# A change to a kernel

A Trainium2 kernel in raw Bass. Each change is traced through the code before it is run; then its result is given, and at the end why.

## The inputs

From the reference program:

~~~python
D_MODEL = 2048
BATCH = 1
SEQ = 256
DEPTH = 1
CHUNK = 64
EPS = 1e-6
GLA_HEADS = 4
GLA_DK = 128
GLA_DV = 256
GLA_GATE_RANK = 16
GLA_GATE_TAU = 16.0
GDN_HEADS = 8
GDN_DK = 128
GDN_DV = 128
GDN_CONV = 4
MIX_WIDTH = GLA_HEADS * GLA_DV + GDN_HEADS * GDN_DV
GLA_QK = GLA_HEADS * GLA_DK
GLA_V = GLA_HEADS * GLA_DV
GDN_QK = GDN_HEADS * GDN_DK
GDN_V = GDN_HEADS * GDN_DV
SPLIT_SIZES = (GLA_QK, GLA_QK, GLA_V, GLA_GATE_RANK, GLA_V,
               GDN_QK, GDN_QK, GDN_V, GDN_HEADS, GDN_HEADS, GDN_V)
IN_COLS = sum(SPLIT_SIZES)
D_FF = ((8 * D_MODEL // 3 + 255) // 256) * 256
kernel_name = "hybrid_gla_gated_deltanet_block"
_drawn_inputs = setup_inputs
def setup_inputs(seed: int = 0) -> dict:
    key = jax.random.key(seed)
    ks = jax.random.split(key, 20)
    f32 = jnp.float32
    def nrm(k, shape, scale):
        return jax.random.normal(k, shape, f32) * scale
    def gain(k, n):
        return 1.0 + 0.02 * jax.random.normal(k, (n,), f32)
    dt = jnp.exp(jax.random.uniform(ks[9], (GDN_HEADS,), f32, np.log(1e-3), np.log(1e-1)))
    dt_bias = dt + jnp.log(-jnp.expm1(-dt))
    return {
        "x": jax.random.normal(ks[0], (BATCH, SEQ, D_MODEL), f32),
        "attn_norm_w": gain(ks[1], D_MODEL),
        "w_in": nrm(ks[2], (D_MODEL, IN_COLS), D_MODEL ** -0.5),
        "gla_gate_w2": nrm(ks[3], (GLA_GATE_RANK, GLA_QK), GLA_GATE_RANK ** -0.5),
        "gla_gate_b": nrm(ks[4], (GLA_QK,), 0.01),
        "gla_norm_w": gain(ks[5], GLA_DV),
        "gdn_conv_w": nrm(ks[6], (GDN_CONV, 2 * GDN_QK + GDN_V), GDN_CONV ** -0.5),
        "gdn_a_log": jnp.log(jax.random.uniform(ks[7], (GDN_HEADS,), f32, 1.0, 16.0)),
        "gdn_dt_bias": dt_bias,
        "gdn_norm_w": gain(ks[8], GDN_DV),
        "w_out": nrm(ks[10], (MIX_WIDTH, D_MODEL), MIX_WIDTH ** -0.5),
        "ffn_norm_w": gain(ks[11], D_MODEL),
        "w_gate": nrm(ks[12], (D_MODEL, D_FF), D_MODEL ** -0.5),
        "w_up": nrm(ks[13], (D_MODEL, D_FF), D_MODEL ** -0.5),
        "w_down": nrm(ks[14], (D_FF, D_MODEL), D_FF ** -0.5),
        "final_norm_w": gain(ks[15], D_MODEL),
    }
def setup_inputs(seed=0):
    import zlib
    import numpy as np
    out = dict(_drawn_inputs(seed))
    spreads = {}
    factors = {'gla_gate_b': 8.0,
     'gla_norm_w': 6.693,
     'gdn_norm_w': 7.032,
     'ffn_norm_w': 4.437,
     'final_norm_w': 2.746}
    for name, (base, spread) in spreads.items():
        noise = np.random.default_rng([zlib.crc32(name.encode()), seed]).standard_normal(out[name].shape)
        drawn = base * np.exp(spread * noise) if base else spread * noise
        out[name] = __import__('jax').numpy.asarray(drawn.astype(out[name].dtype))
    for name, factor in factors.items():
        out[name] = (out[name] * factor).astype(out[name].dtype)
    return out
~~~

## The kernel

This version passes the check below. Parts that the changes do not touch are left out, as marked.

~~~python
from contextlib import ExitStack
import concourse.bass as bass
from concourse import mybir
F32 = mybir.dt.float32
F32R = mybir.dt.float32r
ALU = mybir.AluOpType
ACT = mybir.ActivationFunctionType
AX_X = mybir.AxisListType.X
P = 128
T = 256
NB = T // P
D = 2048
KT = D // P
DFF = 5632
FT = DFF // P
EPS = 1e-6
DK = 128
GLA_HEADS, GDN_HEADS, RANK = 4, 8, 16
TAU = 16.0
TAPS = 4
BASE = 16
LOG_BASE = 4
LEVELS = 7 - LOG_BASE
BLOCKS = P // BASE
LOWER = BASE // 2
A_Q, A_K, A_V, A_LR, A_GATE = 0, 512, 1024, 2048, 2064
B_Q, B_K, B_V, B_A, B_Z = 3088, 4112, 5136, 6160, 6176
COLS = 256
UNIT = 1024
RING = 4
AHEAD = 2
PHASE_STEPS = 32
CONV_STEPS = (12, 16, 24)
POOL_STEPS = (4, 6, 8, 10)
IN_BLOCKS = [c for p in range(4) for c in (B_K + COLS * p, B_Q + COLS * p, B_V + COLS * p, B_Z + COLS * p)]
IN_BLOCKS += [c for g in range(2) for c in (A_Q + COLS * g, A_K + COLS * g, A_V + 512 * g, A_V + 512 * g + COLS)]
IN_BLOCKS += [A_GATE + COLS * h for h in range(GLA_HEADS)]
NBLK = len(IN_BLOCKS)
BLK_UNITS = KT * COLS // UNIT
NARROW = BLK_UNITS
U_OUT = 1 + NBLK * BLK_UNITS
OUT_UNITS = KT * 512 // UNIT
U_GU = U_OUT + 4 * OUT_UNITS
PAIRS = DFF // COLS
GU_UNITS = 2 * BLK_UNITS
U_DOWN = U_GU + PAIRS * GU_UNITS
DOWN_UNITS = FT * 512 // UNIT
U_END = U_DOWN + 4 * DOWN_UNITS
LAST = RING
ACT_COLS = 768
def unit_of(ph, s):
    return 16 * ph + s // 2 + (0 if ph == 0 and s < 8 else 1)
def used_after(b):
    return BLK_UNITS if b == 0 else 1 + BLK_UNITS * (b + 1)
def evicted_after(b):
    return 1 if b == 0 else b + 2
def pairs_of(i):
    b = BASE << i
    return [(slice(e, e + b), slice(e + b, e + 2 * b)) for e in range(0, P, 2 * b)]
OUT_ORDER = list(range(8, KT)) + list(range(8))
def hybrid_block(nc, x, attn_norm_w, w_in, gla_gate_w2, gla_gate_b, gla_norm_w, gdn_conv_w, gdn_a_log,
# ... lines 62 to 64 left out
    with ExitStack() as ctx:
        def sb(name, words, dt=F32, stack=ctx):
            return stack.enter_context(nc.sbuf_tensor(name, [P, words], dt))
        def sem(name):
            return ctx.enter_context(nc.semaphore(name))
        def cut(t, at, *shape):
            n = 1
            for s in shape:
                n *= s
            v = t[:, at:at + n]
            if len(shape) == 2:
                return v.rearrange("p (a b) -> p a b", a=shape[0])
            if len(shape) == 3:
                return v.rearrange("p (a b c) -> p a b c", a=shape[0], b=shape[1])
            return v
# ... lines 80 to 84 left out
        big = sb("big", NB * D)
# ... lines 86 to 105 left out
        after, upto = msum[:, 0, :].bitcast(F32), msum[:, 8, :].bitcast(F32)
        kqv = cut(big, 0, 6, T)
        convd = cut(big, 6 * T, 6, T)
        sumsq = cut(big, 12 * T, 4, T)
        sq_hi, sq_lo = cut(mhi_t, 0, 4, T), cut(mlo_t, 0, 4, T)
        g_up_hi, g_up_lo = cut(mhi_t, 4 * T, 4, P), cut(mlo_t, 4 * T, 4, P)
        gkd = big[:, 0:2048].rearrange("p (b l t) -> p b l t", b=2, l=8)
# ... lines 113 to 167 left out
        psd = [ctx.enter_context(nc.psum_tensor(f"psd{i}", [P, 512], F32)) for i in range(2)]
        psm = [ctx.enter_context(nc.psum_tensor(f"psm{i}", [P, 512], F32)) for i in range(6)]
# ... lines 170 to 186 left out
        ones_done = sem("ones_done")
        conv_step, silu_done, sq_done = sem("conv_step"), sem("silu_done"), sem("sq_done")
        sq_hi_done, sq_lo_done, sq_added = sem("sq_hi_done"), sem("sq_lo_done"), sem("sq_added")
        nsum_ps, ln_done, rn_done, kq_normed = sem("nsum_ps"), sem("ln_done"), sem("rn_done"), sem("kq_normed")
        gu_done, decay_ps, cumb_ps, gam_done, ecum_done = (sem("gu_done"), sem("decay_ps"), sem("cumb_ps"),
                                                           sem("gam_done"), sem("ecum_done"))
        bgam_done, vT_ps, kT_ps, kk_ps, qk_ps = sem("bgam_done"), sem("vT_ps"), sem("kT_ps"), sem("kk_ps"), sem("qk_ps")
        vtok_done, ktok_done, nmat_done, attn_done, qdec_done = (sem("vtok_done"), sem("ktok_done"), sem("nmat_done"),
                                                                 sem("attn_done"), sem("qdec_done"))
# ... lines 196 to 214 left out
        def slot(u):
            return u % RING
        def ring(t, u, k):
            s = slot(u) * UNIT
            return t[:, s:s + UNIT].rearrange("p (k c) -> p k c", k=k)
        @block.sync
        def _(sp):
            def load(u, src, n=None):
                n = u if n is None else n
                sp.wait_ge(lo_done, n - RING + 1)
                sp.dma_start(ring(raw, u, src.shape[1]), src).then_inc(raw_in[slot(u)], 16)
            def rows(w, k0, nk, c0, nc_):
                return w[k0 * P:(k0 + nk) * P, bass.ds(c0, nc_)].rearrange("(k p) c -> p k c", p=P)
            for b in range(NB):
                for h in range(2):
                    at = slice(h * D // 2, (h + 1) * D // 2)
                    sp.dma_start(resid[:, b, at], x_tok[:, b, at]).then_inc(x_in[2 * b + h], 16)
                if b == 0:
# ... lines 233 to 274 left out
        def _(pool):
            made = [0]
            def then(ins):
                made[0] += 1
                ins.then_inc(pool_seq, 1)
                pool.wait_ge(pool_seq, made[0])
            def keep(view, op, base, pattern, cm, fill=0.0):
                then(nc.gpsimd.affine_select(out=view, in_=view, compare_op=op, fill=fill, base=base,
                                             pattern=pattern, channel_multiplier=cm))
# ... lines 284 to 315 left out
            def gla_q(n):
                head, b = divmod(n, 2)
                g, h = divmod(head, 2)
                pool.wait_ge(gexp_done, 2 * n + 2)
                if n >= 2:
                    pool.wait_ge(score_ps, n - b)
                nc.gpsimd.tensor_tensor(gqd[:, b], gexp, gq[:, g, h:h + 1, b * P:(b + 1) * P].to_broadcast([P, 8, P]),
                                        ALU.mult).then_inc(gqd_done, 1)
            def split_lo(u):
                pool.wait_ge(hi_done, u + 1)
                pool.wait_ge(lo_done, u)
                at = slice(slot(u) * UNIT, (slot(u) + 1) * UNIT)
                nc.gpsimd.tensor_tensor(wlo[:, at], raw[:, at], whi[:, at].bitcast(F32), ALU.subtract).then_inc(lo_done, 1)
            for p in range(4):
                for s in POOL_STEPS:
# ... lines 331 to 339 left out
        def _(act):
            def split_hi(u, n=None):
                n = u if n is None else n
                if isinstance(n, int):
                    act.wait_ge(raw_in[slot(u)], 16 * (n // RING + 1) + (16 if slot(u) == 0 and n else 0))
                    if n >= RING:
                        act.wait_ge(unit_used, n - RING + 1)
                nc.scalar.activation(whi[:, slot(u) * UNIT:(slot(u) + 1) * UNIT],
                                     raw[:, slot(u) * UNIT:(slot(u) + 1) * UNIT], ACT.Copy).then_inc(hi_done, 1)
            def split_hi_at(u, rounds, units):
                act.wait_ge(raw_in[slot(u)], rounds * 16 + (16 * (u // RING + 1) + (16 if slot(u) == 0 else 0)))
                act.wait_ge(unit_used, units + (u - RING + 1))
                split_hi(u, units)
            def lnexp_tables():
                nc.scalar.preload_act_table_set("natural_log_exp_and_others")
            def copy(o, i, **kw):
                return nc.scalar.activation(o, i, ACT.Copy, **kw)
            def rsqrt(o, i, tmp, scale, bias, ln_sem, n, done):
                nc.scalar.activation(tmp, i, ACT.Ln, bias=bias, scale=scale).then_inc(ln_sem, 1)
                act.wait_ge(ln_sem, n)
                nc.scalar.activation(o, tmp, ACT.Exp, scale=-0.5).then_inc(done, 1)
            def rms_x(b):
                act.wait_ge(x_in[2 * b], 16)
                nc.scalar.activation(gv_t[:, 0:D // 2], resid[:, b, 0:D // 2], ACT.Square,
                                     accum_out=stat[:, 2 * b:2 * b + 1]).then_inc(ms_act, 1)
                act.wait_ge(ms_total, b + 1)
                act.wait_ge(cst_ready, 1)
                rsqrt(stat[:, 6 + b:7 + b], stat[:, 4 + b:5 + b], stat[:, 24 + b:25 + b], 1.0 / D, eps_c, ms_ln, b + 1,
                      rstd_done)
                act.wait_ge(rstd_done, b + 1)
                copy(resid[:, b, D // 2:], resid[:, b, D // 2:], scale=stat[:, 6 + b:7 + b]).then_inc(x_scaled1, 1)
            def stage_hT(n, g, w, ps):
                act.wait_ge(hT_ps, n + 1)
                if n >= 2:
                    act.wait_ge(hT_lo, n - 1)
                for k in range(4):
                    copy(stage[:, n % 2, k * P:(k + 1) * P], ps[:, k * P:(k + 1) * P],
                         scale=w[:, 4 * g + k:4 * g + k + 1]).then_inc(hT_staged, 1)
# ... lines 378 to 398 left out
                    copy(convin[:, 2 * j:2 * j + 2, TAPS - 1:], two).then_inc(evicted, 1)
                elif b < 16:
                    if b // 4:
                        act.wait_ge(omix_done, b // 4)
                    nc.scalar.activation(gz, two, ACT.Silu).then_inc(evicted, 1)
                elif b < 24:
                    g, j = divmod(b - 16, 4)
                    if j == 0:
                        copy(gq[:, g], two, scale=DK ** -0.5).then_inc(evicted, 1)
                    elif j == 1:
                        copy(gk[:, g], two).then_inc(evicted, 1)
                    else:
                        copy(gv[:, 2 * g + j - 2], two).then_inc(evicted, 1)
                else:
                    act.wait_ge(omix_done, 4 + b - 24)
                    nc.scalar.activation(gz, two, ACT.Silu).then_inc(evicted, 1)
                    lnexp_tables()
            def setup(s):
                if s == 11:
                    lnexp_tables()
                    act.wait_ge(tiny_in, 32)
                    nc.scalar.activation(expa, alog_b, ACT.Exp).then_inc(act_tiny, 1)
                    act.wait_ge(ab_done, 2)
                    nc.scalar.activation(tmp_a, ab[:, :, 0:8], ACT.Abs).then_inc(act_tiny, 1)
                    act.wait_ge(act_tiny, 2)
                    nc.scalar.activation(tmp_a, tmp_a, ACT.Exp, scale=-1.0).then_inc(act_tiny, 1)
                    nc.scalar.activation(tmp_b, ab[:, :, 8:16], ACT.Exp, scale=-1.0).then_inc(act_tiny, 1)
                    act.wait_ge(act_tiny, 4)
                    nc.scalar.activation(tmp_a, tmp_a, ACT.Ln, bias=ones[:, 0:1]).then_inc(act_tiny, 1)
                if s in (12, 13):
                    b = s - 12
                    act.wait_ge(logit_ps, b + 1)
                    if b:
                        act.wait_ge(loga_done, b)
                    nc.scalar.activation(gates, psm[1 + b][:, :], ACT.Abs).then_inc(lnexp, 1)
                    act.wait_ge(lnexp, 3 * b + 1)
                    nc.scalar.activation(gates2, gates, ACT.Exp, scale=-1.0).then_inc(lnexp, 1)
                    act.wait_ge(lnexp, 3 * b + 2)
                    nc.scalar.activation(gates, gates2, ACT.Ln, bias=ones[:, 0:1]).then_inc(lnexp, 1)
                if s == 16:
                    act.wait_ge(cum_ps, 1)
                    nc.scalar.activation(tiny[:, 64:96], psm[3][:, 0:32], ACT.Exp).then_inc(cum_exp, 1)
            def silu(p, s):
                j = s - 26
                act.wait_ge(conv_step, 24 * p + 8 * (j + 1))
                if p:
                    act.wait_ge(ks_ps, p)
                nc.scalar.activation(kqv[:, 2 * j:2 * j + 2, :], convd[:, 2 * j:2 * j + 2, :], ACT.Silu).then_inc(silu_done, 1)
                if j < 2:
                    act.wait_ge(silu_done, 3 * p + j + 1)
                    nc.scalar.activation(sq_hi[:, 2 * j:2 * j + 2, :], kqv[:, 2 * j:2 * j + 2, :], ACT.Square).then_inc(sq_hi_done, 1)
            def out_norm(n, ps, sum_ps, width, dv, s, s0, s1):
                if s == s0:
                    act.wait_ge(o_ps, n + 1)
                    if n:
                        act.wait_ge(on_done, n)
                    nc.scalar.activation(orms, ps, ACT.Square).then_inc(osq_done, 1)
                if s == s1:
                    act.wait_ge(osum_ps, n + 1)
                    o = orms.rearrange("p a t -> p (a t)")[:, 0:width]
                    rsqrt(o, sum_ps, o, 1.0 / dv, eps_c, oln_done, n + 1, orms_done)
            def gdn(p, s):
                n = p + 1
                if s == 1:
                    lnexp_tables()
                    act.wait_ge(nsum_ps, 2 * p + 1)
                    rsqrt(sumsq[:, 0:2], psm[0][:, :].rearrange("p (h t) -> p h t", h=2), sumsq[:, 0:2], 1.0, eps_c,
                          ln_done, 2 * p + 1, rn_done)
                    act.wait_ge(nsum_ps, 2 * p + 2)
                    rsqrt(sumsq[:, 2:4], psm[1][:, :].rearrange("p (h t) -> p h t", h=2), sumsq[:, 2:4], float(DK),
                          dk_eps_c, ln_done, 2 * p + 2, rn_done)
                if s == 2:
                    act.wait_ge(decay_ps, n)
                    act.wait_ge(cumb_ps, n)
                    nc.scalar.activation(gam, psm[4][:, :].rearrange("p (j t) -> p j t", j=4), ACT.Exp).then_inc(gam_done, 1)
                    nc.scalar.activation(ecum, psm[5][:, 0:T].rearrange("p (h t) -> p h t", h=2), ACT.Exp).then_inc(ecum_done, 1)
                if s == 3:
                    act.wait_ge(vT_ps, n)
                    copy(vtok, psm[2][:, :].rearrange("p (j t) -> p j t", j=4)).then_inc(vtok_done, 1)
                    act.wait_ge(kT_ps, n)
                    copy(ktok, psm[3][:, :].rearrange("p (j t) -> p j t", j=4)).then_inc(ktok_done, 1)
                if s == 13:
                    act.wait_ge(wT_ps, n)
                    copy(ylow, psm[2][:, :].rearrange("p (j t) -> p j t", j=4)).then_inc(y_done, 1)
                if 14 <= s < 20 and s % 2 == 0:
                    i = (s - 14) // 2
                    act.wait_ge(t1_ps, LEVELS * p + i + 1)
                    ps = psm[3][:, :].rearrange("p (j t) -> p j t", j=4)
                    if i == 0:
                        copy(t1, ps).then_inc(t1_done, 1)
                    else:
                        for even, odd in pairs_of(i):
                            ins = copy(t1[odd, :, even], ps[odd, :, even])
                        ins.then_inc(t1_done, 1)
                if s == 20:
                    act.wait_ge(z0_ps, n)
                    copy(z0, psm[0][:, 0:T].rearrange("p (h t) -> p h t", h=2)).then_inc(z0_done, 1)
                if s == 21:
                    act.wait_ge(s_ps, n)
                    copy(state, psm[1][:, 0:T].rearrange("p (h t) -> p h t", h=2)).then_inc(s_done, 1)
                if s == 23:
                    act.wait_ge(z1_ps, n)
                    copy(z1, psm[3][:, 0:T].rearrange("p (h t) -> p h t", h=2)).then_inc(z1_done, 1)
                out_norm(p, psm[4][:, :].rearrange("p (h t) -> p h t", h=2), psm[5][:, :], 512, DK, s, 24, 25)
                if s == 26:
                    act.wait_ge(omix_done, n)
                    copy(mhi[:, 8 + 2 * p:10 + 2 * p, :], omix).then_inc(mix_hi, 1)
# ... lines 506 to 526 left out
            def gate_hi(head):
                act.wait_ge(omix_done, 5 + head)
                copy(mhi[:, 2 * head:2 * head + 2, :], omix).then_inc(mix_hi, 1)
# ... lines 530 to 550 left out
            def chunk_tail(c):
                for b in range(NB):
                    act.wait_ge(res_add, 2 * c + b + 1)
                    if 2 * c + b:
                        act.wait_ge(ssq_done, 2 * c + b)
                    nc.scalar.activation(gz.rearrange("p a t -> p (a t)"), resid[:, b, 512 * c:512 * (c + 1)], ACT.Square,
                                         accum_out=stat[:, 8 + 4 * b + c:9 + 4 * b + c]).then_inc(ssq_done, 1)
            for c in range(4):
# ... lines 559 to 567 left out
            def gate_silu(n):
                act.wait_ge(g_scaled, n)
                nc.scalar.activation(fgate, fgate, ACT.Silu).then_inc(g_silu, 1)
# ... lines 571 to 596 left out
            def down_square(c, b):
                act.wait_ge(res_add, 8 + 2 * c + b + 1)
                act.wait_ge(ssq_done, 8 + 2 * c + b)
                nc.scalar.activation(fgate, resid[:, b, 512 * c:512 * (c + 1)], ACT.Square,
                                     accum_out=stat[:, 8 + 4 * b + c:9 + 4 * b + c]).then_inc(ssq_done, 1)
            for c in range(4):
# ... lines 603 to 621 left out
        def _(dve):
            def split_lo(u, n=None):
                n = u if n is None else n
                dve.wait_ge(hi_done, n + 1)
                at = slice(slot(u) * UNIT, (slot(u) + 1) * UNIT)
                nc.vector.tensor_tensor(wlo[:, at], raw[:, at], whi[:, at].bitcast(F32), ALU.subtract).then_inc(lo_done, 1)
            def rms_x(b):
                dve.wait_ge(x_in[2 * b + 1], 16)
                v = resid[:, b, D // 2:]
                nc.vector.tensor_tensor_reduce(gq_t[:, 0:D // 2], v, v, 1.0, 0.0, ALU.mult, ALU.add,
                                               stat[:, 2 * b + 1:2 * b + 2]).then_inc(ms_dve, 1)
                dve.wait_ge(ms_act, b + 1)
                dve.wait_ge(ms_dve, b + 1)
                nc.vector.tensor_tensor(stat[:, 4 + b:5 + b], stat[:, 2 * b:2 * b + 1], stat[:, 2 * b + 1:2 * b + 2],
                                        ALU.add).then_inc(ms_total, 1)
                dve.wait_ge(rstd_done, b + 1)
                nc.vector.tensor_scalar(resid[:, b, 0:D // 2], resid[:, b, 0:D // 2], stat[:, 6 + b:7 + b], None, ALU.mult)\
                    .then_inc(x_scaled0, 1)
            def split_hT(n):
                b, g = n % 2, n % 8 // 2
                k, at = slice(4 * g, 4 * g + 4), slice(b * P, (b + 1) * P)
                s = stage[:, n % 2, :].rearrange("p (k t) -> p k t", k=4)
                dve.wait_ge(hT_staged, 4 * n + 4)
                nc.vector.tensor_copy(hhi[:, k, at], s).then_inc(hT_hi, 1)
                dve.wait_ge(hT_hi, n + 1)
                nc.vector.tensor_tensor(hlo[:, k, at], s, hhi[:, k, at].bitcast(F32), ALU.subtract).then_inc(hT_lo, 1)
            rms_x(0)
            rms_x(1)
# ... lines 650 to 653 left out
            def setup(s):
                if s == 10:
                    dve.wait_ge(ab_ps, 1)
                    nc.vector.tensor_copy(ab, psm[0][:, 0:32].rearrange("p (b c) -> p b c", b=2)).then_inc(ab_done, 1)
                    dve.wait_ge(ab_done, 1)
                    dve.wait_ge(tiny_in, 32)
                    for b in range(NB):
                        ins = nc.vector.tensor_tensor(ab[:, b, 0:8], ab[:, b, 0:8], dtb_b, ALU.add)
                        if b:
                            ins.then_inc(ab_done, 1)
                if s in (12, 13):
                    b = s - 12
                    dve.wait_ge(lnexp, 3 * b + 3)
                    nc.vector.scalar_tensor_tensor(out=loga[:, b, :], in0=psm[1 + b][:, :], scalar=0.0, in1=gates,
                                                   op0=ALU.min, op1=ALU.subtract).then_inc(loga_done, 1)
                if s == 12:
                    dve.wait_ge(act_tiny, 5)
                    nc.vector.scalar_tensor_tensor(out=tmp_a, in0=ab[:, :, 0:8], scalar=0.0, in1=tmp_a,
                                                   op0=ALU.max, op1=ALU.add).then_inc(gdec_step, 1)
                    nc.vector.tensor_scalar(tmp_b, tmp_b, 1.0, None, ALU.add).then_inc(gdec_step, 1)
                    dve.wait_ge(gdec_step, 2)
                    for b in range(NB):
                        nc.vector.scalar_tensor_tensor(out=gdec[:, b, :], in0=tmp_a[:, b, :], scalar=-1.0, in1=expa,
                                                       op0=ALU.mult, op1=ALU.mult).then_inc(gdec_step, 1)
                    nc.vector.reciprocal(beta, tmp_b).then_inc(gdec_step, 1)
                if s == 14:
                    dve.wait_ge(msum_built, 1)
                    nc.vector.tensor_copy(msum, msum_in).then_inc(consts_ready, 1)
                    nc.vector.tensor_copy(ones_r[:, :], ones[:, :]).then_inc(ones_done, 1)
                if s == 15:
                    dve.wait_ge(gdec_step, 5)
                    nc.vector.tensor_copy(g_hi.bitcast(F32R), gdec).then_inc(gdec_step, 1)
                    dve.wait_ge(gdec_step, 6)
                    nc.vector.tensor_tensor(g_lo.bitcast(F32R), gdec, g_hi, ALU.subtract).then_inc(gdec_step, 1)
                if s == 16:
                    dve.wait_ge(loga_done, 2)
                    nc.vector.tensor_copy(loga_hi, loga).then_inc(loga_split, 1)
                    dve.wait_ge(loga_split, 1)
                    nc.vector.tensor_tensor(loga_lo, loga, loga_hi.bitcast(F32), ALU.subtract).then_inc(loga_split, 1)
                if s == 17:
                    dve.wait_ge(cum_exp, 1)
                    dve.wait_ge(gdec_step, 5)
                    nc.vector.tensor_tensor(bsuf, beta, esuf, ALU.mult).then_inc(tiny_done, 1)
                    nc.vector.tensor_scalar(necol, ecol, -1.0, None, ALU.mult).then_inc(tiny_done, 1)
                if s == 24:
                    dve.wait_ge(mask_ready, 1)
                    nc.vector.tensor_tensor(t1[:, 0, :], ident[:, :], block_neg, ALU.mult).then_inc(eye_step, 1)
                    dve.wait_ge(eye_step, 1)
                    nc.vector.tensor_reduce(eye_neg, t1[:, 0, :].rearrange("p (n c) -> p c n", n=BLOCKS), AX_X, ALU.add)\
                        .then_inc(eye_step, 1)
            def conv(p, j):
                dve.wait_ge(evicted, evicted_after(4 * p + j))
                if p == 0 and j == 0:
                    dve.wait_ge(pad_ready, 1)
                    dve.wait_ge(vec_done, 2)
                if p:
                    dve.wait_ge(silu_done, 3 * (p - 1) + j + 1)
                tile0 = {0: 8, 1: 0, 2: 16}[j] + 2 * p
                for tap in range(TAPS):
                    for h in range(2):
                        c = 24 * tap + tile0 + h
                        src = convin[:, 2 * j + h, tap:tap + T]
                        dst = convd[:, 2 * j + h, :]
                        if tap == 0:
                            ins = nc.vector.tensor_scalar(dst, src, conv_w[:, c:c + 1], None, ALU.mult)
                        else:
                            dve.wait_ge(conv_step, 24 * p + 8 * j + 2 * tap - 1 + h)
                            ins = nc.vector.scalar_tensor_tensor(out=dst, in0=src, scalar=conv_w[:, c:c + 1], in1=dst,
                                                                 op0=ALU.mult, op1=ALU.add)
                        ins.then_inc(conv_step, 1)
            def square(p, j):
                dve.wait_ge(silu_done, 3 * p + j + 1)
                if p:
                    dve.wait_ge(kq_normed, 2 * p)
                nc.vector.tensor_tensor(sumsq[:, 2 * j:2 * j + 2], kqv[:, 2 * j:2 * j + 2], kqv[:, 2 * j:2 * j + 2],
                                        ALU.mult).then_inc(sq_done, 1)
                dve.wait_ge(sq_done, 2 * p + j + 1)
                dve.wait_ge(sq_hi_done, 2 * p + j + 1)
                nc.vector.tensor_tensor(sq_lo[:, 2 * j:2 * j + 2], sumsq[:, 2 * j:2 * j + 2],
                                        sq_hi[:, 2 * j:2 * j + 2].bitcast(F32), ALU.subtract).then_inc(sq_lo_done, 1)
            def decays(p, part):
                if p == 0:
                    dve.wait_ge(gdec_step, 7)
                    dve.wait_ge(consts_ready, 1)
                if p:
                    dve.wait_ge(bgam_done, 4 * p)
                for j in range(4):
                    h, b = divmod(j, 2)
                    g = (g_hi, g_lo)[part][:, b, 2 * p + h:2 * p + h + 1]
                    nc.vector.tensor_scalar((g_up_hi, g_up_lo)[part][:, j, :], upto, g, None, ALU.mult).then_inc(gu_done, 1)
            base_steps = 2 + 4 * (BASE - 1)
            def gdn(p, s):
                n = p + 1
                if s in (1, 2):
                    j = s - 1
                    dve.wait_ge(rn_done, 2 * p + j + 1)
                    nc.vector.tensor_tensor(kqv[:, 2 * j:2 * j + 2], kqv[:, 2 * j:2 * j + 2], sumsq[:, 2 * j:2 * j + 2],
                                            ALU.mult).then_inc(kq_normed, 1)
                if s == 2:
                    dve.wait_ge(gam_done, n)
                    for j in range(4):
                        h, b = divmod(j, 2)
                        nc.vector.scalar_tensor_tensor(out=bgam[:, j, :], in0=gam[:, j, :],
                                                       scalar=beta[:, b, 2 * p + h:2 * p + h + 1], in1=upto,
                                                       op0=ALU.mult, op1=ALU.mult).then_inc(bgam_done, 1)
                if s == 3:
                    dve.wait_ge(bgam_done, 4 * n)
                    dve.wait_ge(kk_ps, n)
                    nc.vector.tensor_tensor(nmat, psm[0][:, :].rearrange("p (j t) -> p j t", j=4), bgam, ALU.mult)\
                        .then_inc(nmat_done, 1)
                    dve.wait_ge(nmat_done, n)
                    nc.vector.tensor_tensor(t1, nmat, block_neg.unsqueeze(1).to_broadcast([P, 4, P]), ALU.mult)\
                        .then_inc(base_step, 1)
                    dve.wait_ge(base_step, base_steps * p + 1)
                    nc.vector.tensor_reduce(base_n, t1.rearrange("p j (n c) -> p j c n", n=BLOCKS), AX_X, ALU.add)\
                        .then_inc(base_n_done, 1)
                    if p == 0:
                        dve.wait_ge(eye_step, 2)
                    nc.vector.tensor_copy(base_w, eye_neg.unsqueeze(1).to_broadcast([P, 4, BASE])).then_inc(base_step, 1)
                if s == 3:
                    dve.wait_ge(base_n_done, n)
                    for i in range(2):
                        cols = slice(LOWER * i, BASE)
                        nc.vector.tensor_tensor(sel[i], base_n[:, :, cols].unsqueeze(1).to_broadcast([P, LOWER, 4, BASE - LOWER * i]),
                                                eye_neg[:, LOWER * i:LOWER * (i + 1)].unsqueeze(2).unsqueeze(3)
                                                .to_broadcast([P, LOWER, 4, BASE - LOWER * i]), ALU.mult).then_inc(sel_done, 1)
                if 5 <= s < 12:
                    for r in range((s - 5) * 15 // 7, (s - 4) * 15 // 7):
                        i = r // LOWER
                        if r % LOWER == 0:
                            dve.wait_ge(rows_ps, 2 * p + i + 1)
                        row = psm[4 + i][:, 0:LOWER * 4 * (BASE - LOWER * i)].rearrange("p (s j t) -> p s j t", s=LOWER, j=4)
                        for j in range(4):
                            dve.wait_ge(base_step, base_steps * p + (4 * r + j - 1 if r else 2))
# ... lines 788 to 796 left out
                if s == 12:
# ... lines 798 to 800 left out
                    dve.wait_ge(ecum_done, n)
                    dve.wait_ge(kq_normed, 2 * n)
                    nc.vector.tensor_tensor(qdec, kqv[:, 2:4, P:T], ecum, ALU.mult).then_inc(qdec_done, 1)
                if 14 <= s < 20 and s % 2:
                    i = (s - 14) // 2
                    if i < LEVELS - 1:
                        dve.wait_ge(yd_ps, (LEVELS - 1) * p + i + 1)
                        ps = psm[5][:, :].rearrange("p (j t) -> p j t", j=4)
                        for even, odd in [(slice(0, P), slice(0, P))] if i == 0 else pairs_of(i):
                            ins = nc.vector.tensor_tensor(ylow[odd, :, even], ylow[odd, :, even], ps[odd, :, even], ALU.subtract)
                        ins.then_inc(y_done, 1)
                    dve.wait_ge(wd_ps, LEVELS * p + i + 1)
                    ps = psm[4][:, :].rearrange("p (j t) -> p j t", j=4)
                    for even, odd in [(slice(0, P), slice(0, P))] if i == 0 else pairs_of(i):
                        ins = nc.vector.tensor_tensor(wup[even, :, odd], wup[even, :, odd], ps[even, :, odd], ALU.subtract)
                    ins.then_inc(w_done, 1)
                if s == 20:
# ... lines 818 to 840 left out
                if s == 27:
                    dve.wait_ge(mix_hi, n)
                    k = slice(8 + 2 * p, 10 + 2 * p)
                    nc.vector.tensor_tensor(mlo[:, k, :], omix, mhi[:, k, :].bitcast(F32), ALU.subtract).then_inc(mix_lo, 1)
            def gla(g, s):
                for hb in range(4):
# ... lines 847 to 853 left out
                        nc.vector.tensor_tensor(gkd[:, b], gexp, gk[:, g, h:h + 1, b * P:(b + 1) * P].to_broadcast([P, 8, P]),
                                                ALU.mult).then_inc(gkd_done, 1)
                    if s == s0 + 5:
                        dve.wait_ge(score_ps, n + 1)
                        if n:
                            dve.wait_ge(gattn_done, n)
                        for k in range(2):
                            nc.vector.tensor_tensor(gprod[:, 4 * k:4 * k + 4], psm[2 + k][:, :].rearrange("p (l t) -> p l t", l=4),
                                                    mask[:, 4 * k:4 * k + 4], ALU.mult).then_inc(prod_done, 1)
                        dve.wait_ge(prod_done, 2 * n + 2)
                        if head >= 1:
                            dve.wait_ge(o_ps, 4 + max(0, head - 1))
                        nc.vector.tensor_reduce(gattn[:, h, 2 * b, :], gprod.rearrange("p l t -> p t l"), AX_X, ALU.add)\
                            .then_inc(gattn_done, 1)
                    if s == s0 + 7 and b:
                        dve.wait_ge(osq_done, 5 + head)
                        nc.vector.tensor_tensor(orms[:, 0, :], orms[:, 0, :], orms[:, 1, :], ALU.add).then_inc(sq_added, 1)
                    if s == s0 + 10 and b:
                        dve.wait_ge(orms_done, 5 + head)
                        o = orms.rearrange("p a t -> p (a t)")[:, 0:T]
                        for a in range(2):
                            ins = nc.vector.scalar_tensor_tensor(out=gon[:, head, a * T:(a + 1) * T], in0=psm[5][:, a * T:(a + 1) * T],
                                                                 scalar=gla_w[:, a:a + 1], in1=o, op0=ALU.mult, op1=ALU.mult)
                            if a:
                                ins.then_inc(on_done, 1)
            def gate(head, part):
                if part == 0:
                    dve.wait_ge(evicted, evicted_after(24 + head))
                    dve.wait_ge(on_done, 5 + head)
                    dve.wait_ge(mix_lo, 4 + head)
                    nc.vector.tensor_tensor(omix, gon[:, head, :].rearrange("p (a t) -> p a t", a=2), gz, ALU.mult)\
                        .then_inc(omix_done, 1)
                else:
                    dve.wait_ge(mix_hi, 5 + head)
                    k = slice(2 * head, 2 * head + 2)
                    nc.vector.tensor_tensor(mlo[:, k, :], omix, mhi[:, k, :].bitcast(F32), ALU.subtract).then_inc(mix_lo, 1)
            for ph in range(7):
                for s in range(PHASE_STEPS):
                    if ph == 0 and s == 8:
                        split_lo(NARROW + AHEAD)
                    if s % 2 == 0 and unit_of(ph, s) + AHEAD >= RING and not (1 <= ph <= 4 and s in POOL_STEPS):
                        if 1 <= ph <= 4 and s == POOL_STEPS[-1] + 2:
                            dve.wait_ge(lo_done, unit_of(ph, s) + AHEAD)
                        split_lo(unit_of(ph, s) + AHEAD)
                    if ph == 0:
                        setup(s)
                    if ph < 4 and s in CONV_STEPS:
                        conv(ph, CONV_STEPS.index(s))
                    if ph < 4 and s in (28, 29):
                        square(ph, s - 28)
                    if ph < 4 and s in (29, 30):
                        decays(ph, s - 29)
                    if 1 <= ph <= 4:
                        gdn(ph - 1, s)
                    if ph >= 5:
                        gla(ph - 5, s)
                    if ph == 6 and s in (9, 17, 25):
                        gate(s // 8 - 1, 0)
                    if ph == 6 and s in (11, 19, 27):
                        gate(s // 8 - 1, 1)
            def add_chunk(c, banks, units):
                dve.wait_ge(unit_used, units)
                for b in range(NB):
                    ps = banks[b]
                    nc.vector.tensor_tensor(resid[:, b, 512 * c:512 * (c + 1)], resid[:, b, 512 * c:512 * (c + 1)],
                                            ps[:, :], ALU.add).then_inc(res_add, 1)
            for c in range(4):
                for q in range(OUT_UNITS):
                    split_lo(U_OUT + OUT_UNITS * c + q + AHEAD)
                    if c == 0 and q == 0:
                        gate(3, 0)
                    if c == 0 and q == 1:
                        gate(3, 1)
                        dve.wait_ge(x_again, 32)
                    if c and q == 0:
                        add_chunk(c - 1, out_banks[c - 1], U_OUT + OUT_UNITS * c)
                    if c and q == 3:
                        for b in range(NB):
                            split_hT(8 + 2 * (c - 1) + b)
            def rms_total():
                nc.vector.tensor_reduce(stat[:, 16:18], stat[:, 8:16].rearrange("p (b c) -> p b c", b=2), AX_X, ALU.add)\
                    .then_inc(ss_done, 1)
            def gate_scale(n):
                two = fgate.rearrange("p (a t) -> p a t", a=2)
                nc.vector.tensor_tensor(two, psd[0][:, :].rearrange("p (a t) -> p a t", a=2),
                                        rb[:, :].unsqueeze(1).to_broadcast([P, 2, T]), ALU.mult).then_inc(g_scaled, 1)
            def up_and_product(n, lo_out, hi_in):
                dve.wait_ge(unit_used, n * GU_UNITS + (U_GU + GU_UNITS))
                nc.vector.tensor_tensor(fup.rearrange("p (a t) -> p a t", a=2), psd[1][:, :].rearrange("p (a t) -> p a t", a=2),
                                        rb[:, :].unsqueeze(1).to_broadcast([P, 2, T]), ALU.mult).then_inc(u_scaled, 1)
                dve.wait_ge(u_scaled, n + 1)
                dve.wait_ge(g_silu, n + 1)
                nc.vector.tensor_tensor(fprod, fup, fgate, ALU.mult).then_inc(f_done, 1)
                dve.wait_ge(f_hi, n + 1)
                nc.vector.tensor_tensor(lo_out, fprod, hi_in, ALU.subtract).then_inc(f_lo, 1)
            split_lo(U_GU + 2)
            add_chunk(3, out_banks[3], U_GU)
            split_lo(U_GU + 3)
            for b in range(NB):
                split_hT(14 + b)
# ... lines 954 to 973 left out
            for c in range(4):
                for q in range(DOWN_UNITS):
# ... lines 976 to 978 left out
                    if c and q == 6:
                        dve.wait_ge(ssq_done, 8 + 2 * c)
                        dve.wait_ge(fw_in, 16)
                        cols = slice(512 * (c - 1), 512 * c)
                        for b in range(NB):
                            nc.vector.tensor_tensor(resid[:, b, cols], resid[:, b, cols], final_w[:, cols], ALU.mult)\
# ... lines 985 to 991 left out
                if c < 3:
                    add_chunk(c, down_banks[c], U_DOWN + DOWN_UNITS * (c + 1))
            cols = slice(512 * 3, D)
            for b in range(NB):
                last = (fup, fprod)[b]
# ... lines 997 to 1008 left out
        def _(pe):
            def mm(o, w, m, start=True, stop=True):
                return nc.tensor.matmul(o, w, m, start=start, stop=stop, skip_group_check=True)
            def three(o, wh, wl, xh, xl, start, stop):
                mm(o, wh, xh, start, False)
                mm(o, wh, xl, False, False)
                return mm(o, wl, xh, False, stop)
# ... lines 1016 to 1019 left out
            def turn(b, g, ps):
                for k in range(4):
                    ins = nc.tensor.transpose(ps[:, k * P:(k + 1) * P], resid[:, b, (4 * g + k) * P:(4 * g + k + 1) * P],
                                              ident[:, :])
                ins.then_inc(hT_ps, 1)
# ... lines 1025 to 1030 left out
            def dense(ps, u, k0, half, tokens_on_partitions=False, signal=True):
                wh, wl = ring(whi, u, 4), ring(wlo, u, 4)
                for k in (2 * half, 2 * half + 1):
                    kt = k0 + k
                    for a in range(2):
                        o = ps[:, a * T:(a + 1) * T]
                        start, stop = kt == 0 and a == 0, kt == KT - 1
                        at = slice(a * P, (a + 1) * P)
                        if tokens_on_partitions:
                            mm(o, hhi[:, kt, at], wh[:, k, :], start, False)
                            mm(o, hhi[:, kt, at], wl[:, k, :], False, False)
                            ins = mm(o, hlo[:, kt, at], wh[:, k, :], False, stop)
                        else:
                            ins = three(o, wh[:, k, at], wl[:, k, at], hhi[:, kt, :], hlo[:, kt, :], start, stop)
                if half:
                    ins.then_inc(unit_used, 1)
            def setup(s):
                if s == 9:
                    pe.wait_ge(evicted, 2)
                    for b in range(NB):
                        ins = nc.tensor.transpose(psm[0][:, 16 * b:16 * b + 16], lowrank[32:48, b * P:(b + 1) * P],
                                                  ident[32:48, 32:48])
                    ins.then_inc(ab_ps, 1)
                    pe.wait_ge(gate_in, 32)
                    for b in range(NB):
                        mm(psm[1 + b][:, :], lowrank[0:RANK, b * P:(b + 1) * P], w2_sb, True, False)
                        mm(psm[1 + b][:, :], ones[0:1, :], gb_sb, False, True).then_inc(logit_ps, 1)
                if s == 15:
                    pe.wait_ge(gdec_step, 5)
                    pe.wait_ge(consts_ready, 1)
                    mm(psm[3][:, 0:16], upto, gdec.rearrange("p b h -> p (b h)"))
                    mm(psm[3][:, 16:32], after, gdec.rearrange("p b h -> p (b h)")).then_inc(cum_ps, 1)
            def gdn(p, s):
                n = p + 1
                if s == 0:
                    if p:
                        pe.wait_ge(z0_done, p)
                        pe.wait_ge(s_done, p)
                    for j in range(2):
                        pe.wait_ge(sq_lo_done, 2 * p + j + 1)
                        if p == 0:
                            pe.wait_ge(ones_done, 1)
                        mm(psm[j][:, :], ones_r[:, :], sq_hi[:, 2 * j:2 * j + 2].rearrange("p h t -> p (h t)"), True, False)
                        mm(psm[j][:, :], ones_r[:, :], sq_lo[:, 2 * j:2 * j + 2].rearrange("p h t -> p (h t)"), False, True)\
                            .then_inc(nsum_ps, 1)
                if s == 1:
                    pe.wait_ge(gu_done, 8 * n)
                    if p:
                        pe.wait_ge(on_done, p)
                        pe.wait_ge(vnew_done, 2 * p)
                    for g in (g_up_hi, g_up_lo):
                        ins = mm(psm[4][:, :], msum[:, 0, :], g.rearrange("p j t -> p (j t)"), g is g_up_hi, g is g_up_lo)
                    ins.then_inc(decay_ps, 1)
                    for g in (g_up_hi, g_up_lo):
                        ins = mm(psm[5][:, 0:T].rearrange("p (h t) -> p h t", h=2), ones_r[:, :],
                                 g.rearrange("p (h b) t -> p h b t", b=2)[:, :, 1, :], g is g_up_hi, g is g_up_lo)
                    ins.then_inc(cumb_ps, 1)
                    for j in range(4):
                        h, b = divmod(j, 2)
                        ins = nc.tensor.transpose(psm[2][:, j * P:(j + 1) * P], kqv[:, 4 + h, b * P:(b + 1) * P], ident[:, :])
                    ins.then_inc(vT_ps, 1)
                if s == 3:
                    pe.wait_ge(kq_normed, 2 * p + 1)
                    for j in range(4):
                        h, b = divmod(j, 2)
                        k = kqv[:, h, b * P:(b + 1) * P]
                        ins = nc.tensor.transpose(psm[3][:, j * P:(j + 1) * P], k, ident[:, :])
                    ins.then_inc(kT_ps, 1)
                    for j in range(4):
                        h, b = divmod(j, 2)
                        k = kqv[:, h, b * P:(b + 1) * P]
                        ins = mm(psm[0][:, j * P:(j + 1) * P], k, k)
                    ins.then_inc(kk_ps, 1)
                if s == 4:
                    pe.wait_ge(kq_normed, 2 * n)
                    for j in range(4):
                        h, b = divmod(j, 2)
                        at = slice(b * P, (b + 1) * P)
                        ins = mm(psm[1][:, j * P:(j + 1) * P], kqv[:, h, at], kqv[:, 2 + h, at])
                    ins.then_inc(qk_ps, 1)
                if s == 5:
                    pe.wait_ge(ecum_done, n)
                    for i in range(2):
                        pe.wait_ge(sel_done, 2 * p + i + 1)
                        mm(psm[4 + i][:, 0:LOWER * 4 * (BASE - LOWER * i)], block_neg,
                           sel[i].rearrange("p s j t -> p (s j t)")).then_inc(rows_ps, 1)
                if s == 13:
                    pe.wait_ge(w_done, (1 + LEVELS) * p + 1)
                    pe.wait_ge(vtok_done, n)
                    for j in range(4):
                        ins = nc.tensor.transpose(psm[2][:, j * P:(j + 1) * P], wup[:, j, :], ident[:, :])
                    ins.then_inc(wT_ps, 1)
                if 14 <= s < 20:
                    i = (s - 14) // 2
                    if s % 2 == 0:
                        if i == 0:
                            pe.wait_ge(nmask_done, n)
                        pe.wait_ge(y_done, LEVELS * p + i + 1)
                        pe.wait_ge(ktok_done, n)
                        for j in range(4):
                            o = psm[3][:, j * P:(j + 1) * P]
                            if i == 0:
                                ins = mm(o, nmask[:, j, :], ylow[:, j, :])
                            else:
                                for even, odd in pairs_of(i):
                                    ins = mm(o[odd, even], nmat[even, j, odd], ylow[even, j, even])
# ... lines 1137 to 1168 left out
                if s == 22:
                    pe.wait_ge(s_done, n)
                    for h in range(2):
                        ins = mm(psm[2][:, h * P:(h + 1) * P], kqv[:, h, P:T], state[:, h, :])
                    ins.then_inc(ks_ps, 1)
                if s == 23:
# ... lines 1175 to 1191 left out
            def gla(g, s):
                for hb in range(4):
# ... lines 1194 to 1207 left out
                    if s == s0 + 4:
# ... lines 1209 to 1214 left out
                        for lev in range(7):
                            i = lev + 1 - b
                            mm(psm[2 + lev // 4][:, (lev % 4) * P:(lev % 4 + 1) * P], gkd[:, b, i, :], gqd[:, b, i, :])
                        at = slice(b * P, (b + 1) * P)
                        ins = mm(psm[3][:, 3 * P:], gk[:, g, h, at], gq[:, g, h, at])
                        if b:
# ... lines 1221 to 1223 left out
                    if s == s0 + 7 and b:
# ... lines 1225 to 1227 left out
                        for a in range(2):
                            o = psm[5][:, a * T:(a + 1) * T]
                            c = slice(a * P, (a + 1) * P)
                            mm(o, gv[:, head, 0, c], gattn[:, h, 0:2, :].rearrange("p i t -> p (i t)"), a == 0, False)
                            ins = mm(o[:, P:T], gv[:, head, 1, c], gattn[:, h, 2, :], False, True)
# ... lines 1233 to 1259 left out
            def dense_rows(banks, u, act_hi, act_lo, tiles, first, last):
                wh, wl = ring(whi, u, 2), ring(wlo, u, 2)
                for b in range(NB):
                    at = slice(b * P, (b + 1) * P)
                    o = banks[b][:, :]
                    for k in range(2):
                        kt = tiles[k]
                        mm(o, act_hi[:, kt, at], wh[:, k, :], first and k == 0, False)
                        mm(o, act_hi[:, kt, at], wl[:, k, :], False, False)
                        ins = mm(o, act_lo[:, kt, at], wh[:, k, :], False, last and k == 1)
                ins.then_inc(unit_used, 1)
# ... lines 1271 to 1293 left out
            def gate_or_up(ps, u, q):
                for half in range(2):
                    dense(ps, u, 4 * (q % BLK_UNITS), half)
# ... lines 1297 to 1335 left out
            for b in range(NB):
                at = slice(b * P, (b + 1) * P)
                for q in range(DOWN_UNITS - LAST, DOWN_UNITS):
                    u = U_DOWN + 3 * DOWN_UNITS + q
# ... lines 1340 to 1346 left out
_INS = ["x", "attn_norm_w", "w_in", "gla_gate_w2", "gla_gate_b", "gla_norm_w", "gdn_conv_w", "gdn_a_log",
        "gdn_dt_bias", "gdn_norm_w", "w_out", "ffn_norm_w", "w_gate", "w_up", "w_down", "final_norm_w"]
def kernel(**inputs):
# ... lines 1350 to 1355 left out
    for name in _INS:
        a = _np.ascontiguousarray(inputs[name])
        arrays[f"in_{name}_dram"] = a
        args.append(nc.dram_tensor(f"in_{name}_dram", a.shape, _mybir.dt.from_np(a.dtype), kind="ExternalInput").ap())
    args.append(nc.dram_tensor("out_0_dram", (1, T, D), _mybir.dt.float32, kind="ExternalOutput").ap())
# ... lines 1361 to 1364 left out
~~~

## The check

Each version is built for the chip and then run in the instruction-level simulator with its race detector on. The run must end, and the outputs must be finite and agree with the reference within bounds. A version can fail by a data race, a semaphore race, a deadlock, NaN or inf, wrong values, a read of memory that it has not written, or a refusal by the build. The simulator fills memory that was never written with NaN and refuses most reads of bytes that still belong to an earlier tile. The race detector takes semaphore waits and drains, with what follows from them, as order. Queue order serves between TensorE's matmuls and transposes, except in the row-tile case below; on another engine it does not order a compute instruction's write after an earlier compute instruction's read, whatever the distance. It also counts as data races, when nothing orders them, two engines on one PSUM bank and 32-partition quadrant, reads included; two matmuls from different row tiles of one tiling mode into one bank and quadrant; and two Pool instructions in which different Q7 cores both read or both write the same 16 partitions, the cores being counted from each operand's start partition. A wait on an engine's compute instruction covers its earlier compute instructions. Most reads of SBUF or PSUM bytes last written under another tensor's name are refused, padding included.

## Change 1, to the kernel above

~~~diff
--- before.py
+++ after.py
@@ -735,8 +735,6 @@
                 if p == 0:
                     dve.wait_ge(gdec_step, 7)
                     dve.wait_ge(consts_ready, 1)
-                if p:
-                    dve.wait_ge(bgam_done, 4 * p)
                 for j in range(4):
                     h, b = divmod(j, 2)
                     g = (g_hi, g_lo)[part][:, b, 2 * p + h:2 * p + h + 1]
@@ -901,8 +899,8 @@
                         conv(ph, CONV_STEPS.index(s))
                     if ph < 4 and s in (28, 29):
                         square(ph, s - 28)
-                    if ph < 4 and s in (29, 30):
-                        decays(ph, s - 29)
+                    if ph < 4 and s in (21, 23):
+                        decays(ph, s // 2 - 10)
                     if 1 <= ph <= 4:
                         gdn(ph - 1, s)
                     if ph >= 5:
~~~

### Trace

1. The diff, in order.
   - Hunk 1: `decays` loses `if p: dve.wait_ge(bgam_done, 4 * p)`. This touches semaphore `bgam_done` and, through the writes that follow, `g_up_hi`, `g_up_lo` and `gu_done`.
   - Hunk 2: for ph 0..3, `decays` moves from s = 29, 30 to s = 21, 23, and its part becomes `s // 2 - 10`.

2. Index. 21 // 2 - 10 = 0 and 23 // 2 - 10 = 1, so part 0 (hi) precedes part 1 (lo), as at 29 and 30. Each call adds 4 to `gu_done`, 8 per p. `pe.wait_ge(gu_done, 8 * n)` with n = p + 1 asks for 8, 16, 24, 32, so the totals match.

3. Phase 0 inputs. `decays(0, 0)` waits for `gdec_step` 7. The increments are 2 at s = 12, then 2 `gdec`, then 1 reciprocal, making 5; s = 15 adds 2 more, making 7. `consts_ready` comes at s = 14. Both stand earlier on the DVE queue than s = 21, so neither wait can block. `g_hi`, `g_lo` and `upto` are thus written before use.

4. Does a write of `g_up` at s = 21 overtake the PE's reading of the previous pair? Take ph = 1, p = 1. The earlier values are read in PE `gdn(0, 1)`: two matmuls into `psm[4]` ending in `decay_ps`, and two into `psm[5]` ending in `cumb_ps`. ACT in `gdn(0, 2)` waits for both at 1 before `gam_done` becomes 1. DVE in `gdn(0, 2)` executes `dve.wait_ge(gam_done, n)` with n = 1. That stands at s = 2 of the same phase, 19 steps before the new write. For ph = 3 the value is 3 throughout. The matmul reads are therefore ordered before the overwrite. The write-after-write between pairs follows the same chain: DVE, `gu_done`, PE, ACT, DVE.

5. What did the removed wait provide? It asked for `bgam_done` at 4p. In phase ph = p, DVE `gdn(p - 1, 3)` runs `dve.wait_ge(bgam_done, 4 * n)` with n = p, the same number: 4, 8, 12. It precedes s = 21 on that queue, so the deleted line adds nothing at the new place.

6. Was `gu_done` carrying order for `gam`, `ecum`, or later DVE reads? ACT overwrites `gam` and `ecum` in `gdn(p, 2)` after `decay_ps` and `cumb_ps`, which follow PE `gdn(p, 1)`. Formerly `gu_done` covered DVE work up to s = 30; now it covers work up to s = 23. The `bgam` reads of `gam` at s = 2 and the `qdec` read of `ecum` at s = 12 remain covered. For anything later, PE `gdn(p, 0)` waits `sq_lo_done` at 2p + 1 and 2p + 2. The last of these is incremented by `square(p, 1)` at DVE s = 29, after every other DVE step through s = 28 and that phase's `on_done`. A wait on an engine's compute instruction covers its earlier compute instructions, so PE already stands after s = 29. `on_done` and `vnew_done` at s = 1 add more waits, but on DVE work that `sq_lo_done` already covers.

7. Can the early increments satisfy a wait meant for the previous pair? PE `gdn(p - 1, 1)` waits for 8p. The next eight start only after DVE has seen `gam_done` at p, which follows that PE wait. No increment can arrive while the wait is pending.

8. Aliasing: does other live data occupy the bytes between s = 21 and s = 30? `g_up_hi` is columns 4T..4T + 512 of `mhi_t`, that is 1024..1536. `sq_hi` is 0..1024. If `mhi` views the tensor in T-wide rows, `gdn` writes rows 8 + 2p and upward, starting at column 2048, while rows 4 and 5 are written by `gate_hi(2)` in phase 6. The `mlo_t` layout mirrors this. In phase 0 the printed setup steps after s = 16 touch `bsuf`, `necol`, `t1` and `eye_neg`. The definitions of lines 86 to 105 and parts of `gdn` are left out, so an alias there is not judged.

9. Queue blocking. For p > 0 the moved calls contain no wait at all, and for p = 0 step 3 shows satisfied ones. Nothing new can close a cycle. Operands, engines and shapes are those of the old calls; each write uses `tensor_scalar` with a [P, 1] scalar, a form the Trainium skill's Vector page describes.

10. Weighing. No printed line opposes the move. The riskiest access is the overwrite of `g_up_hi` at s = 21 against the PE decay matmuls, and it is closed by `dve.wait_ge(gam_done, n)` at s = 2, since ACT reaches `gam_done` only after `decay_ps` and `cumb_ps`. The forecast is a pass, with a small remainder for hidden aliases.

Verdict before the run: it passes the check (chance of passing: 93 in 100).

### Result

The version failed with a data race.

~~~text
RaceCondition: Single-core race (core 0)
READ(big) without proper synchronization with prior op WRITE(big) which is Activation instruction #81, but this READ is only synchronized with Activation instructions through #80.
Prior Instruction I-1156 : ACT Activation wait:S[conv_step]>=24 out=[dt.float32@big_set+1024:[[4096, 128], [1, 512]]] in=[dt.float32@big_set+2560:[[4096, 128], [1, 512]], 0, 1, 0] func=ActivationFunctionType.Silu  update:S[silu_done]++1
Current Instruction I-4732 :  PE Matmult out=[dt.float32@psm2_set:[[512, 128], [1, 128]]] in=[dt.float32@ident_set:[[128, 128], [1, 128]], dt.float32@big_set+1024:[[4096, 128], [1, 128]]] start_tensor_calc=True stop_tensor_calc=True is_transpose=True tile_size=(128, 128) tile_position=(0, 0) 
~~~

## Trying a fix

The message pairs Activation #81, the Silu of `silu(0, 2)` (`conv_step` 24, input at `convd` column 2560), with the PE transpose in `gdn(0, 1)` that reads `kqv[:, 4]`, column 1024 of `big`, into `psm2`. PE's `sq_lo_done` waits reach only #80, through `square`. Nothing there waits for the third `silu_done`. The order used to come by accident: DVE at s = 30 ran `split_lo`, whose `hi_done` wait likely covers the ACT queue past s = 28, and then `decays(0, 1)`, so `gu_done` 8 carried it. Moving `decays` to 21 and 23 set the fault off; step 6 considered only DVE work. Every p loses this order. PE must wait for `silu_done` 3n before the transposes. Waiting there keeps the early decays; a DVE wait would undo them.

~~~diff
--- before.py
+++ after.py
@@ -1084,4 +1084,5 @@
                                  g.rearrange("p (h b) t -> p h b t", b=2)[:, :, 1, :], g is g_up_hi, g is g_up_lo)
                     ins.then_inc(cumb_ps, 1)
+                    pe.wait_ge(silu_done, 3 * n)
                     for j in range(4):
                         h, b = divmod(j, 2)
~~~

Three `silu_done` increments per p make 3n exactly the V activation for each n. The next increment, in `silu(p + 1, 0)`, waits for `ks_ps`, which PE raises at s = 22 after this wait, so no semaphore race arises. ACT needs only `conv_step` and earlier PE work for `silu(p, 2)`, so no cycle appears. The K and Q readers already wait for `kq_normed`. The remaining risk is another order that `gu_done` carried into left-out lines. Chance of passing: 91 in 100.

The patched version passed the check.

The run confirms that one PE wait for `silu_done` 3n clears the race and that the check finds no second one; the patched version was not run on a chip. The patch cures the fault and keeps the early `decays`. "a DVE wait would undo them" is false: one in `square(p, 1)`, before `sq_lo_done`, leaves them early. Step 6 did not consider "only DVE work": it named ACT's `gam` and `ecum` writes. The `hi_done` path was a guess at left-out lines there; the next section gets it by elimination. The message shows the lost order at p = 0 only, so "Every p loses this order" is not shown by the run.

## Why change 1 failed

The check's own rule decides: a read of bytes that another engine wrote needs an order from that write made by semaphore waits or drains, directly or through other engines. Before the change the path was transitive and nowhere stated. At s = 30 DVE ran `split_lo` for unit 16 + 2 = 18, waiting `hi_done` 19, before `decays(0, 1)`. Between `square(0, 1)`, through which PE still reaches only #80, and `decays(0, 1)`, that is DVE's only wait on ACT. The version before the change passed, so that ACT split must follow the SiLU, although its line is left out. A chip is exposed too: the Trainium skill's architecture page calls unsynced concurrent access a real hazard. No run on a chip shows wrong data.

The trace in hindsight. Step 6 went wrong. It asked what `gu_done` carried for "`gam`, `ecum`, or later DVE reads", named ACT's overwrites of those two but never its third SiLU, and relied on "PE already stands after s = 29". The lost order hung on the `hi_done` wait at DVE s = 30, one step later than that. Its phrase "that phase's `on_done`" also fails at p = 0, since phase 0 runs no `gdn`.

Its closing remark that "`on_done` and `vnew_done` at s = 1 add more" is no help at p = 0, because both waits sit under `if p:`.

Step 4 visited the four matmuls behind `pe.wait_ge(gu_done, 8 * n)` in PE's s == 1 block, but no step visited the transposes after them. The transpose of `kqv[:, 4 + h, b * P:(b + 1) * P]` is printed there, its writer is `silu` with j = 2, and `square` waits only for `silu_done` 3p + 1 and 3p + 2. That showed the missing direct wait, which the patched version supplies, so step 10's "No printed line opposes the move" was false. Step 10 also ranked the `g_up_hi` overwrite as riskiest, though step 4 had closed it soundly.

To carry over. When a producer that increments a semaphore is moved earlier, list every read and write after the waits on that semaphore, including those of other buffers. For each, find the earlier conflicting access and the wait, drain or other order that the check accepts, direct or through another engine, that still orders the two.
